# A change to a kernel

A Trainium2 kernel in raw Bass for eight cores. Each change is traced through the code before it is run; then its result is given, and at the end why.

## The inputs

From the reference program:

~~~python
D_MODEL = 1024
BATCH = 2
SEQ = 8192
DEPTH = 1
HEAD_DIM = 64
N_Q_HEADS = D_MODEL // HEAD_DIM
N_KV_HEADS = N_Q_HEADS // 8
GROUP = N_Q_HEADS // N_KV_HEADS
WINDOW = 128
BLOCK = 128
ATTN_WIDTH = N_Q_HEADS * HEAD_DIM
KV_WIDTH = N_KV_HEADS * HEAD_DIM
CONV_WIDTH = D_MODEL
CONV_K = 3
N_BRANCH = 2
D_FF = -(-8 * D_MODEL // (3 * 256)) * 256
IN_WIDTH = ATTN_WIDTH + 2 * KV_WIDTH + 3 * CONV_WIDTH + N_BRANCH * D_MODEL
N_MOD = 6
EPS = 1e-6
kernel_name = "hybrid_swa_sink_shortconv_gated_merge_adaln_block"
def setup_inputs(seed: int = 0) -> dict:
    key = jax.random.key(seed)
    ks = jax.random.split(key, 16)
    f32 = jnp.float32
    nrm = lambda k, shape, s: jax.random.normal(k, shape, f32) * s
    return {
        "x": nrm(ks[0], (BATCH, SEQ, D_MODEL), 1.0),
        "c": nrm(ks[1], (BATCH, D_MODEL), 1.0),
        "w_ada": nrm(ks[2], (DEPTH, D_MODEL, N_MOD * D_MODEL), D_MODEL ** -0.5),
        "b_ada": nrm(ks[3], (DEPTH, N_MOD * D_MODEL), 0.02),
        "g_mix": 1.0 + nrm(ks[4], (DEPTH, D_MODEL), 0.02),
        "w_in": nrm(ks[5], (DEPTH, D_MODEL, IN_WIDTH), D_MODEL ** -0.5),
        "b_in": nrm(ks[6], (DEPTH, IN_WIDTH), 0.02),
        "sinks": nrm(ks[7], (DEPTH, N_Q_HEADS), 0.5),
        "conv_w": nrm(ks[8], (DEPTH, CONV_K, CONV_WIDTH), CONV_K ** -0.5),
        "w_out": nrm(ks[9], (DEPTH, D_MODEL, D_MODEL), D_MODEL ** -0.5),
        "g_ffn": 1.0 + nrm(ks[10], (DEPTH, D_MODEL), 0.02),
        "w_ffn_in": nrm(ks[11], (DEPTH, D_MODEL, 2 * D_FF), D_MODEL ** -0.5),
        "w_ffn_out": nrm(ks[12], (DEPTH, D_FF, D_MODEL), D_FF ** -0.5),
        "g_final": 1.0 + nrm(ks[13], (D_MODEL,), 0.02),
    }
~~~

## The kernel

This version passes the check below. Parts that the changes do not touch are left out, as marked.

~~~python
import contextlib
import numpy as np
import concourse.bass as bass
import concourse.mybir as mybir
from concourse.bass_utils import run_bass_kernel_spmd
F32 = mybir.dt.float32
BF16 = mybir.dt.bfloat16
AF = mybir.ActivationFunctionType
ALU = mybir.AluOpType
AX = mybir.AxisListType
D = 1024
NT = 2048
NTH = NT + 128
DFF = 2816
NFC = 22
FGROUPS = [list(range(0, 8)), list(range(8, 15)), list(range(15, 22))]
NZ = 50
EPS = 1e-6
NCORES = 8
CW = 410
NCST = 163
class Op:
    __slots__ = ("eng", "fns", "deps", "cost", "prio", "dma", "nbytes", "idx", "sem", "value", "need",
                 "start", "end", "clock", "left", "users", "lat")
class Prog:
    ENGS = ("pe", "act", "dve", "pool", "sp")
    WINDOW = 0.25
    def __init__(self):
        self.ops = []
        self.segs = {}
        self.prio = 0.0
        self.sem_prev = {}
    def _touch(self, space, lo, hi):
        segs = self.segs.setdefault(space, [])
        out = []
        i = 0
        n = len(segs)
        a, b = 0, n
        while a < b:
            m = (a + b) // 2
            if segs[m][1] <= lo:
                a = m + 1
            else:
                b = m
        i = a
        pos = lo
        new = []
        j = i
        while j < n and segs[j][0] < hi:
            s = segs[j]
            if s[0] > pos:
                g = [pos, s[0], None, []]
                new.append(g)
                out.append(g)
                pos = s[0]
            if s[0] < pos:
                new.append([s[0], pos, s[2], list(s[3])])
                s = [pos, s[1], s[2], s[3]]
            if s[1] > hi:
                mid = [s[0], hi, s[2], list(s[3])]
                new.append(mid)
                out.append(mid)
                new.append([hi, s[1], s[2], s[3]])
                pos = hi
            else:
                new.append(s)
                out.append(s)
                pos = s[1]
            j += 1
        if pos < hi:
            g = [pos, hi, None, []]
            new.append(g)
            out.append(g)
        segs[i:j] = new
        return out
    def op(self, eng, fns, reads=(), writes=(), cost=0.3, dma=None, nbytes=0, prio=None, after=(), lat=0.0):
        o = Op()
        o.eng, o.cost, o.dma, o.nbytes, o.lat = eng, cost, dma, nbytes, lat
        o.fns = fns if isinstance(fns, list) else [fns]
        o.idx = len(self.ops)
        o.prio = self.prio if prio is None else prio
        o.deps = {}
        o.need = False
        for iv in reads:
            for s in self._touch(*iv):
                if s[2] is not None:
                    o.deps[s[2].idx] = "raw"
                s[3].append(o)
        for iv in writes:
            for s in self._touch(*iv):
                if s[2] is not None:
                    o.deps.setdefault(s[2].idx, "waw")
                for rd in s[3]:
                    if rd is not o:
                        o.deps.setdefault(rd.idx, "war")
                s[2] = o
                s[3] = []
        for p in after:
            o.deps.setdefault(p.idx, "raw")
        if dma is not None:
            if dma in self.sem_prev:
                o.deps[self.sem_prev[dma].idx] = "raw"
            self.sem_prev[dma] = o
        o.deps.pop(o.idx, None)
        self.ops.append(o)
        return o
    def schedule(self):
        ops = self.ops
        for o in ops:
            o.users = []
        for o in ops:
            o.left = len(o.deps)
            for d in o.deps:
                ops[d].users.append(o)
# ... lines 115 to 123 left out
        while done < len(ops):
# ... lines 125 to 151 left out
            else:
                o.end = free[e]
            done += 1
            for u in o.users:
                kind = u.deps[o.idx]
                if u.eng == e and o.dma is None:
                    r = o.end if (e == "pe" or kind == "war") else o.end + 0.06
                else:
                    r = o.end + (0.25 if e == "pe" else 0.12)
                u.value = None
                if u.left == len(u.deps):
                    u.start = 0.0
                u.start = max(u.start, r)
                u.left -= 1
                if u.left == 0:
                    ready[u.eng].append(u)
        self.order = order
        return order
    def link(self):
        ops = self.ops
        for o in ops:
            for d, kind in o.deps.items():
                p = ops[d]
                if p.dma is None and o.dma is None and p.eng == o.eng and (p.eng == "pe" or kind == "war"):
                    continue
                p.need = True
# ... lines 178 to 193 left out
        total = len(ops)
# ... lines 195 to 225 left out
        self.waits = waits
    def replay(self, eng, engine, sems):
        for o in self.order[eng]:
            for s, v in self.waits[o.idx].items():
                engine.wait_ge(sems[s], v)
            ins = None
            for fn in o.fns:
                ins = fn(engine)
            if o.dma is not None:
                ins.then_inc(sems[o.dma], 16)
            elif o.need:
                ins.then_inc(sems[eng], 1)
class Buf:
    def __init__(self, nc, name, offset, n, dt):
        self.t = nc.alloc_sbuf_tensor_at(name, [128, n], dt, offset=offset)
        self.at, self.n = offset, n
        self.es = 4 if dt == F32 else 2
    def __getitem__(self, ab):
        a, b = ab
        return self.t[:, a:b]
    def iv(self, a=0, b=None):
        b = self.n if b is None else b
        return ("s", self.at + a * self.es, self.at + b * self.es)
def act_us(n, ptr=1):
    return 0.17 + 0.09 * ptr + n * 0.000833
def dve_us(n, rate=1.0, psum=False):
    return (0.21 if psum else 0.17) + n * 0.00104 / rate
def pool_us(n):
    return 0.15 + n * 0.0023
MM = 0.2158
def build_program():
    nc = bass.Bass("TRN2", target_bir_lowering=False)
    P = Prog()
    def din(name, shape):
        return nc.dram_tensor(name, list(shape), F32, kind="ExternalInput").ap()
    xt_d = din("xt", [4, 128, 4096])
# ... lines 262 to 270 left out
    mscr_d = nc.dram_tensor("mscr", [4, 4, 1024], F32, kind="Internal").ap()
    out_d = nc.dram_tensor("out", [4, 128, 4096], F32, kind="ExternalOutput").ap()
    base = 16512
    A_X = base
    A_H = A_X + 65536
    A_MG = A_H + 34816
    A_K = A_MG + 32768
    A_V = A_K + 4352
    A_WS = A_V + 4352
    A_AT = A_WS + 16384
    A_C = A_AT + 48384
    def buf(name, at, n, dt):
        return Buf(nc, name, at, n, dt)
    X = buf("xres", A_X, 16384, F32)
    H = buf("h", A_H, 8 * NTH, BF16)
    MG = buf("mg", A_MG, 16384, BF16)
    KT = buf("kT", A_K, NTH, BF16)
    VS = buf("vS", A_V, NTH, BF16)
    WS = buf("ws", A_WS, 8192, BF16)
    QT = buf("qT", A_AT, 2048, BF16)
    U = buf("u", A_AT + 4096, 2052, F32)
    CV = buf("cv", A_AT + 12320, 2048, F32)
    TA = buf("ta", A_AT + 20512, 2048, F32)
    CX = buf("cx", A_AT + 28704, 820, F32)
    TG = buf("tg", A_AT + 32000, 1024, F32)
    RD = buf("rden", A_AT + 36096, 512, F32)
    NR = buf("nrm", A_AT + 38144, 768, F32)
    PT = buf("pT", A_AT + 41216, 3072, BF16)
    VT = buf("vT", A_AT + 47360, 512, BF16)
    XH = buf("xh", A_AT, 1024, F32)
    XN0 = buf("xn0", A_AT + 12320, 4096, BF16)
    XNH = buf("xnH", A_AT + 20512, 1024, BF16)
    XN = buf("xn", A_MG + 4096, 4096, BF16)
    WA = [buf("wadaA", A_MG, 8192, BF16), buf("wadaB", A_MG + 16384, 8192, BF16)]
    MROW = buf("mrow", A_MG + 12288, 1024, F32)
    FS = buf("fws", A_AT + 12320, 8192, BF16)
    SQ = buf("sq", A_AT + 28704, 1536, F32)
    ACC = buf("acc", A_AT, 1024, F32)
    RS = buf("rs", A_AT + 4096, 2048, F32)
    SG = buf("sg", A_AT + 41216, 1536, BF16)
    FO = buf("fwo", A_WS, 8192, BF16)
    F2 = buf("fws2", A_K, 4096, BF16)
    F3 = buf("fws3", A_AT + 34848, 2048, BF16)
    at = A_C
    places = {}
    for name, n, dt in (("cst", NCST, F32), ("mask", 896, BF16), ("onesf", 128, F32), ("onesb", 64, BF16),
                        ("scf", 8, F32), ("scb", 8, BF16), ("screp", 256, BF16), ("esink", 8, F32), ("hb", NZ, F32),
                        ("modc", 48, F32), ("a1", 8, F32), ("a2", 8, F32), ("ga1", 8, F32), ("eps", 1, F32),
# ... lines 319 to 322 left out
    CST, MASK, ONESF, ONESB = places["cst"], places["mask"], places["onesf"], places["onesb"]
    SCF, SCB, SCREP, ESINK, HB = places["scf"], places["scb"], places["screp"], places["esink"], places["hb"]
    MODC, A1, A2, GA1, EPSC, MC4 = places["modc"], places["a1"], places["a2"], places["ga1"], places["eps"], places["mc4"]
    SS, RSTD, IDENT = places["ss"], places["rstd"], places["ident"]
    O_C, O_BADA, O_GMIX, O_GFFN, O_GFIN, O_BIN, O_SINK, O_CONV, O_FLAG = 0, 8, 56, 64, 72, 80, 130, 138, 162
    def cst(o, n=1):
        return CST[o, o + n]
    cst_iv = CST.iv()
    es = contextlib.ExitStack()
    with es:
        psum = es.enter_context(nc.psum_tensor("psum", [128, 4096], F32))
        def bank(b, n=1):
            return psum[:, b * 512:(b + n) * 512]
        def pv_(b, n=1):
            return ("p", b, b + n)
        banks = [0, 1, 2, 3]
        rot = [0]
        def nb():
            rot[0] += 1
            return banks[rot[0] % len(banks)]
        def h_iv(col, n):
            return [H.iv(k * NTH + col, k * NTH + col + n) for k in range(8)]
        def hk(k, col, n):
            return H[k * NTH + col, k * NTH + col + n]
        h3 = H.t[:].rearrange("p (k t) -> p k t", k=8)
        P.prio = 0
        P.op("sp", lambda e: e.dma_start(out=CST.t[:], in_=cst_d), writes=[cst_iv], dma="d_cst", cost=0.1, nbytes=83000)
        P.op("pool", lambda e: e.dma_start(out=IDENT.t[:], in_=msk_d[:, 896:1024]), writes=[IDENT.iv()], dma="d_id", cost=0.6, nbytes=65536)
        def load_x(tt, src, after=()):
            last = None
            for q in range(2):
                a = tt * 4096 + q * 2048
                last = P.op("sp", lambda e, a=a, q=q: e.dma_start(out=X[a, a + 2048], in_=src[tt, :, q * 2048:(q + 1) * 2048]),
                     writes=[X.iv(a, a + 2048)], dma=f"d_x{tt}{q}", cost=0.1, nbytes=1048576, after=after)
            return last
        load_x(0, xtok_d)
        P.op("sp", lambda e: e.dma_start(out=XH.t[:], in_=xhalo_d), writes=[XH.iv()], dma="d_xh", cost=0.1, nbytes=524288)
        def load_wada(v, st, parts=4, after=()):
            w = 8192 // parts
            out = []
            for q in range(parts):
                out.append(P.op("pool", lambda e, q=q: e.dma_start(out=st[q * w, (q + 1) * w], in_=wada_d[v, :, q * w:(q + 1) * w]),
                                writes=[st.iv(q * w, (q + 1) * w)], dma=f"d_wa{st.at}_{q}", cost=0.7, nbytes=4194304 // parts, after=after))
            return out
        load_wada(1, WA[0])
        wa_parts = load_wada(0, WA[1])
        zsrc = {}
        for zi in range(NZ):
            zsrc[zi] = (win_d, zi)
        for co in range(8):
            zsrc[NZ + co] = (wout_d, co)
        zloaded = set()
        def load_z(zi, after=()):
            if zi in zloaded or zi not in zsrc:
                return
# ... lines 378 to 390 left out
        load_x(3, xtok_d, after=(x2,))
        P.op("dve", lambda e: e.memset(EPSC.t[:], EPS), writes=[EPSC.iv()], cost=0.1)
        P.op("dve", lambda e: e.memset(ONESF.t[:], 1.0), writes=[ONESF.iv()], cost=0.2)
        P.op("dve", lambda e: e.memset(ONESB.t[:], 1.0), writes=[ONESB.iv()], cost=0.2)
        P.op("act", lambda e: e.activation(out=SCF.t[:], in_=cst(O_C, 8), func=AF.Silu), reads=[cst_iv], writes=[SCF.iv()], cost=1.5)
        P.op("dve", lambda e: e.tensor_copy(out=SCB.t[:], in_=SCF.t[:]), reads=[SCF.iv()], writes=[SCB.iv()], cost=0.17)
        P.op("dve", lambda e: e.tensor_copy(out=SCREP.t[:].rearrange("p (k n) -> p k n", k=8),
                                            in_=SCF.t[:].rearrange("p (k o) -> p k o", o=1).to_broadcast([128, 8, 32])),
             reads=[SCF.iv()], writes=[SCREP.iv()], cost=0.5)
        P.op("dve", lambda e: e.tensor_scalar(out=HB.t[:], in0=cst(O_BIN, NZ), scalar1=0.5, scalar2=None, op0=ALU.mult),
             reads=[cst_iv], writes=[HB.iv()], cost=0.2)
        P.op("act", lambda e: e.activation(out=ESINK.t[:], in_=cst(O_SINK, 8), func=AF.Exp), reads=[cst_iv], writes=[ESINK.iv()], cost=1.5)
        def rstd_of(total, n, sd):
            b = nb()
            P.op("pe", [lambda e: e.matmul(bank(b)[:, 0:n], lhsT=ONESF.t[:], rhs=total[0][total[1], total[1] + n], start=True, stop=True)],
                 reads=[ONESF.iv(), total[0].iv(total[1], total[1] + n)], writes=[pv_(b)], cost=4 * n / 2400 + 0.2)
            d, o = sd
            P.op("act", lambda e: e.activation(out=d[o, o + n], in_=bank(b)[:, 0:n], func=AF.Sqrt, bias=EPSC.t[:], scale=1.0 / D),
                 reads=[pv_(b), EPSC.iv()], writes=[d.iv(o, o + n)], cost=act_us(n))
            P.op("dve", lambda e: e.reciprocal(out=d[o + n, o + 2 * n], in_=d[o, o + n]),
                 reads=[d.iv(o, o + n)], writes=[d.iv(o + n, o + 2 * n)], cost=0.1 + n * 0.0066)
        def scaled(src, a, n, rs, hcol, eng):
            d, o = rs
            P.op(eng, lambda e: e.tensor_tensor(out=h3[:, :, hcol:hcol + n], in0=src[a, a + 8 * n].rearrange("p (k t) -> p k t", k=8),
                                                in1=d[o, o + n].rearrange("p (o t) -> p o t", o=1).to_broadcast([128, 8, n]), op=ALU.mult),
                 reads=[src.iv(a, a + 8 * n), d.iv(o, o + n)], writes=h_iv(hcol, n),
                 cost=dve_us(8 * n) if eng == "dve" else pool_us(8 * n))
        def affine(hcol, n, acol, shcol, ivs):
            for k in range(8):
                P.op("dve", lambda e, k=k: e.tensor_scalar(out=hk(k, hcol, n), in0=hk(k, hcol, n), scalar1=acol[:, k:k + 1],
                                                           scalar2=shcol[:, k:k + 1], op0=ALU.mult, op1=ALU.add),
                     reads=ivs + [H.iv(k * NTH + hcol, k * NTH + hcol + n)], writes=[H.iv(k * NTH + hcol, k * NTH + hcol + n)],
                     cost=dve_us(n, 4))
        def stats(src, a, nblk, s0, out):
            for i in range(nblk):
                P.op("act", lambda e, i=i: e.activation(out=out[i * 1024, (i + 1) * 1024], in_=src[a + i * 1024, a + (i + 1) * 1024],
                                                        func=AF.Square, accum_out=SS[s0 + i, s0 + i + 1]),
                     reads=[src.iv(a + i * 1024, a + (i + 1) * 1024)], writes=[out.iv(i * 1024, (i + 1) * 1024), SS.iv(s0 + i, s0 + i + 1)],
                     cost=1.24)
        def roots(s0, n):
            P.op("act", lambda e: e.activation(out=RSTD[s0, s0 + n], in_=SS[s0, s0 + n], func=AF.Sqrt, bias=EPSC.t[:], scale=1.0 / D),
                 reads=[SS.iv(s0, s0 + n), EPSC.iv()], writes=[RSTD.iv(s0, s0 + n)], cost=1.6)
            P.op("dve", lambda e: e.reciprocal(out=RSTD[s0, s0 + n], in_=RSTD[s0, s0 + n]),
                 reads=[RSTD.iv(s0, s0 + n)], writes=[RSTD.iv(s0, s0 + n)], cost=0.16)
        def scale(src, a, nblk, s0, out, engs):
            for i in range(nblk):
                io = dict(reads=[src.iv(a + i * 1024, a + (i + 1) * 1024), RSTD.iv(s0 + i, s0 + i + 1)],
                          writes=[out.iv(i * 1024, (i + 1) * 1024)])
                if engs[i] == "act":
                    P.op("act", lambda e, i=i: e.activation(out=out[i * 1024, (i + 1) * 1024], in_=src[a + i * 1024, a + (i + 1) * 1024],
                                                            func=AF.Copy, scale=RSTD[s0 + i, s0 + i + 1]), cost=1.15, **io)
                else:
                    P.op("dve", lambda e, i=i: e.tensor_scalar(out=out[i * 1024, (i + 1) * 1024], in0=src[a + i * 1024, a + (i + 1) * 1024],
                                                               scalar1=RSTD[s0 + i, s0 + i + 1], scalar2=None, op0=ALU.mult), cost=0.75, **io)
        def turn(xn, nblk, hcol, bks, engs):
            n = nblk * 128
            per = 1024 // n
            for g in range(8 // per):
                b = bks[g] if bks else nb()
                tp = bank(b).bitcast(BF16)
                P.op("pe", [lambda e, j=j, i=i, g=g, tp=tp: e.transpose(tp[:, j * n + i * 128:j * n + (i + 1) * 128],
                                                                 xn[i * 1024 + (g * per + j) * 128, i * 1024 + (g * per + j + 1) * 128],
                                                                 IDENT.t[:]) for j in range(per) for i in range(nblk)],
                     reads=[xn.iv(), IDENT.iv()], writes=[pv_(b)], cost=0.105 * per * nblk)
                for j in range(per):
                    k = g * per + j
                    io = dict(reads=[pv_(b), A1.iv(), MODC.iv(0, 8)], writes=[H.iv(k * NTH + hcol, k * NTH + hcol + n)])
                    src = tp[:, j * n:(j + 1) * n]
                    if engs[g % len(engs)] == "act":
                        P.op("act", lambda e, k=k, src=src: e.activation(out=hk(k, hcol, n), in_=src, func=AF.Identity,
                                                                         bias=MODC[k, k + 1], scale=A1[k, k + 1]), cost=act_us(n), **io)
                    else:
                        P.op("dve", lambda e, k=k, src=src: e.tensor_scalar(out=hk(k, hcol, n), in0=src, scalar1=A1[k, k + 1],
                                                                            scalar2=MODC[k, k + 1], op0=ALU.mult, op1=ALU.add),
                             cost=dve_us(n, 1, True), **io)
        def prep(tt):
            stats(X, tt * 4096, 4, 1 + 4 * tt, XN)
            roots(1 + 4 * tt, 4)
            scale(X, tt * 4096, 4, 1 + 4 * tt, XN, ("act", "dve", "act", "dve"))
        def turned(tt):
            turn(XN, 4, 128 + 512 * tt, None, ("dve",))
        stats(X, 0, 4, 1, XN0)
        stats(XH, 0, 1, 0, XNH)
        roots(0, 5)
        scale(X, 0, 4, 1, XN0, ("dve", "act", "dve", "dve"))
        scale(XH, 0, 1, 0, XNH, ("act",))
        def mods_cols(v, st, half):
            b = nb()
            for k in range(8):
                P.op("pe", [lambda e, k=k, j=j: e.matmul(bank(b)[:, j:j + 1], lhsT=st[k * 1024 + j * 128, k * 1024 + (j + 1) * 128],
                                                         rhs=SCB[k, k + 1], start=(k == 0 and j == 0), stop=(k == 7 and j == 7),
                                                         skip_group_check=True) for j in range(8)],
                     reads=[st.iv(k * 1024, (k + 1) * 1024), SCB.iv()], writes=[pv_(b)], cost=0.8)
            P.op("dve", lambda e: e.tensor_tensor(out=MODC[v * 8, v * 8 + 8], in0=bank(b)[:, 0:8], in1=cst(O_BADA + 8 * v, 8), op=ALU.add),
                 reads=[pv_(b), cst_iv], writes=[MODC.iv(v * 8, v * 8 + 8)], cost=0.2)
        mods_cols(1, WA[0], 0)
        P.op("dve", lambda e: e.scalar_tensor_tensor(out=A1.t[:], in0=MODC[8, 16], scalar=1.0, in1=cst(O_GMIX, 8), op0=ALU.add, op1=ALU.mult),
             reads=[MODC.iv(8, 16), cst_iv], writes=[A1.iv()], cost=0.2)
        mods_cols(0, WA[1], 0)
        turn(XN0, 4, 128, (4, 5, 6, 7), ("dve", "act"))
        turn(XNH, 1, 0, None, ("act", "dve"))
        uses = {zi: 4 for zi in range(NZ + 8)}
        for zi in [0, 1] + [2 + 6 * c + which for c in range(8) for which in (2, 3)]:
            uses[zi] = 5
        def used(zi):
            uses[zi] -= 1
            if uses[zi] == 0:
                load_z(zi + 8)
        def group(zi, col, n):
# ... lines 500 to 505 left out
            return b
        def bias(zi):
            return cst(O_BIN + zi)
        def k_tile(col, n):
# ... lines 510 to 524 left out
        def k_v(tt):
            k_tile(128 + 512 * tt, 512)
            v_tile(128 + 512 * tt, 512)
        def ZB(c, which):
            return 2 + 6 * c + which
        Q_, GA_, CX_, CC_, CB_, GC_ = range(6)
        marks = []
# ... lines 532 to 592 left out
        def kbs(s):
            return [kb for kb in (2 * s - 1, 2 * s) if kb <= 15]
# ... lines 595 to 620 left out
        def pv(c, s, o):
            def part(kb, bk, c0, w, p0, start):
                out = []
                for den in (0, 256):
# ... lines 625 to 631 left out
            def ivs(kb):
                return [VS.iv((kb + 1) * 128, (kb + 2) * 128), ONESB.iv(), PT.iv(o, o + 1024)]
# ... lines 634 to 658 left out
        def merge(c, i):
            a = 256 * i
            no = (i % 3) * 256
            m0 = c * 2048 + a
            P.op("pool", lambda e: e.tensor_tensor(out=MG[m0, m0 + 256], in0=NR[no, no + 256], in1=CV[a, a + 256], op=ALU.add),
                 reads=[NR.iv(no, no + 256), CV.iv(a, a + 256)], writes=[MG.iv(m0, m0 + 256)], cost=pool_us(256))
        def mods_rows(slot, v):
            load_wada(v, WA[1], 2, after=(marks[-1],))
            for hf in range(2):
                b = nb()
                P.op("pe", [lambda e, i=i, q=q, b=b, hf=hf: e.matmul(bank(b)[32 * q:32 * q + 32, :], lhsT=SCREP[(4 * i + q) * 32, (4 * i + q + 1) * 32],
                                                         rhs=WA[1][(4 * i + q) * 1024 + hf * 512, (4 * i + q) * 1024 + hf * 512 + 512],
                                                         start=(i == 0), stop=(i == 1), skip_group_check=True, tile_position=(0, 32 * q))
                            for i in range(2) for q in range(4)],
                     reads=[WA[1].iv(), SCREP.iv()], writes=[pv_(b)], cost=0.8)
                P.op("act", lambda e, hf=hf, b=b: e.activation(out=MROW[hf * 512, hf * 512 + 512], in_=bank(b), func=AF.Copy),
                     reads=[pv_(b)], writes=[MROW.iv(hf * 512, hf * 512 + 512)], cost=act_us(512, 0))
            dv = ("d", slot, slot + 1)
            P.op("sp", lambda e: e.dma_start(out=mscr_d[slot], in_=MROW.t[0:128:32, :]), reads=[MROW.iv()], writes=[dv],
                 dma="d_mr", cost=0.1, nbytes=16384)
            mo = slot * 32
            P.op("sp", lambda e: e.dma_start(out=MC4[mo, mo + 32].rearrange("p (q j) -> p q j", q=4),
                                             in_=mscr_d[slot].rearrange("q (j p) -> p q j", p=128),
                                             allow_slow_non_contiguous=True),
                 reads=[dv], writes=[MC4.iv(mo, mo + 32)], dma="d_mc", cost=0.1, nbytes=600000)
            P.op("dve", lambda e: e.tensor_reduce(out=MODC[v * 8, v * 8 + 8], in_=MC4[mo, mo + 32].rearrange("p (q j) -> p j q", q=4),
                                                  axis=AX.X, op=ALU.add),
                 reads=[MC4.iv(mo, mo + 32)], writes=[MODC.iv(v * 8, v * 8 + 8)], cost=0.2)
            P.op("dve", lambda e: e.tensor_tensor(out=MODC[v * 8, v * 8 + 8], in0=MODC[v * 8, v * 8 + 8], in1=cst(O_BADA + 8 * v, 8), op=ALU.add),
                 reads=[MODC.iv(v * 8, v * 8 + 8), cst_iv], writes=[MODC.iv(v * 8, v * 8 + 8)], cost=0.2)
            if v == 4:
                P.op("dve", lambda e: e.scalar_tensor_tensor(out=A2.t[:], in0=MODC[32, 40], scalar=1.0, in1=cst(O_GFFN, 8),
                                                             op0=ALU.add, op1=ALU.mult),
                     reads=[MODC.iv(32, 40), cst_iv], writes=[A2.iv()], cost=0.2)
            if v == 2:
                P.op("dve", lambda e: e.tensor_scalar(out=GA1.t[:], in0=MODC[16, 24], scalar1=0.5, scalar2=None, op0=ALU.mult),
                     reads=[MODC.iv(16, 24)], writes=[GA1.iv()], cost=0.2)
        pos = [100.0]
        def step_pos(n=1):
            pos[0] += n
            P.prio = pos[0]
# ... lines 700 to 708 left out
        def attn(c, s):
            o = scores(c, s)
            pv(c, s, o)
        for c in range(8):
            conv_done.clear()
            if c == 0:
# ... lines 715 to 718 left out
                for t in range(4):
# ... lines 720 to 727 left out
                    if t > 0:
                        seq += conv[max(2, cut[t - 1]):cut[t]]
                seq += conv[cut[3]:cut[4]]
            else:
                seq = [lambda t=t: q_tile(c, t) for t in range(4)] + [lambda t=t: ga_tile(c, t) for t in range(4)] + conv_seq(c, False)
            n = len(seq)
            first = n - 18
            steps = 0
            for i, f in enumerate(seq):
                step_pos()
                f()
                if c == 3 and i < 4:
                    load_x(i, xt_d, after=(marks[-1],))
                if c in (1, 2) and i == 2:
                    mods_rows(2 * (c - 1), (3, 4, 2, 5)[2 * (c - 1)])
                if c in (1, 2) and i == 14:
                    mods_rows(2 * (c - 1) + 1, (3, 4, 2, 5)[2 * (c - 1) + 1])
                if i >= first and steps < 9 and (i - first) % 2 == 1:
                    attn(c, steps)
                    steps += 1
            while steps < 9:
                attn(c, steps)
                steps += 1
            assert not pending
        def xi(tt, co, lo=0, n=512):
            a = (tt * 8 + co) * 512 + lo
            return a, a + n
        sqn = [0]
        def square_add(tt, co, lo, n, acc, addeng):
            a0, a1 = xi(tt, co, lo, n)
            if co == 0:
                P.op("act", lambda e: e.activation(out=ACC[acc, acc + n], in_=X[a0, a1], func=AF.Square),
                     reads=[X.iv(a0, a1)], writes=[ACC.iv(acc, acc + n)], cost=act_us(n, 0))
                return
            o = (sqn[0] % 3) * 512
            sqn[0] += 1
            P.op("act", lambda e: e.activation(out=SQ[o, o + n], in_=X[a0, a1], func=AF.Square),
                 reads=[X.iv(a0, a1)], writes=[SQ.iv(o, o + n)], cost=act_us(n, 0))
            P.op(addeng, lambda e: e.tensor_tensor(out=ACC[acc, acc + n], in0=ACC[acc, acc + n], in1=SQ[o, o + n], op=ALU.add),
                 reads=[ACC.iv(acc, acc + n), SQ.iv(o, o + n)], writes=[ACC.iv(acc, acc + n)],
                 cost=pool_us(n) if addeng == "pool" else dve_us(n))
        def w_out(tt, co):
            zi = NZ + co
            s = zi % 8
            b = nb()
            P.op("pe", [lambda e, c=c: e.matmul(bank(b), lhsT=WS[s * 1024 + c * 128, s * 1024 + (c + 1) * 128],
                                                rhs=MG[c * 2048 + tt * 512, c * 2048 + (tt + 1) * 512], start=(c == 0), stop=(c == 7))
                        for c in range(8)],
                 reads=[WS.iv(s * 1024, (s + 1) * 1024)] + [MG.iv(c * 2048 + tt * 512, c * 2048 + (tt + 1) * 512) for c in range(8)],
                 writes=[pv_(b)], cost=8 * MM)
            a0, a1 = xi(tt, co)
            P.op("dve", lambda e: e.scalar_tensor_tensor(out=X[a0, a1], in0=bank(b), scalar=GA1[co, co + 1], in1=X[a0, a1],
                                                         op0=ALU.mult, op1=ALU.add),
                 reads=[pv_(b), GA1.iv(), X.iv(a0, a1)], writes=[X.iv(a0, a1)], cost=dve_us(512, 1, True))
            square_add(tt, co, 0, 512, (tt % 2) * 512, "pool")
        def second_norm(tt):
            ro = (tt % 2) * 1024
            rstd_of((ACC, (tt % 2) * 512), 512, (RS, ro))
            P.prio = pos[0] + 9
            for k in range(8):
                a = tt * 4096 + k * 512
                P.op("dve", lambda e, a=a, k=k: e.tensor_tensor(out=hk(k, 128 + 512 * tt, 512), in0=X[a, a + 512], in1=RS[ro + 512, ro + 1024], op=ALU.mult),
                     reads=[X.iv(a, a + 512), RS.iv(ro + 512, ro + 1024)], writes=[H.iv(k * NTH + 128 + 512 * tt, k * NTH + 640 + 512 * tt)],
                     cost=dve_us(512))
            affine(128 + 512 * tt, 512, A2.t, MODC[24, 32], [A2.iv(), MODC.iv(24, 32)])
        floaded = set()
        sgn = [0]
        def fslot(zi):
            if zi < LASTZ + 8:
                return FS, zi % 8 * 1024
            i = zi - LASTZ - 8
            return (F2, i * 1024) if i < 4 else (F3, (i - 4) * 1024)
        LASTZ = 2 * FGROUPS[2][0]
        def load_f(zi):
            if zi in floaded or zi >= 2 * NFC:
                return
            floaded.add(zi)
            w, o = fslot(zi)
            P.op("pool", lambda e: e.dma_start(out=w[o, o + 1024], in_=wfi_d[zi]),
                 writes=[w.iv(o, o + 1024)], dma=f"d_f{w.at}_{o}", cost=0.6, nbytes=524288)
        def load_fo(jl, j):
            P.op("pool", lambda e: e.dma_start(out=FO[jl * 1024, (jl + 1) * 1024], in_=wfo_d[j]),
                 writes=[FO.iv(jl * 1024, (jl + 1) * 1024)], dma=f"d_fo{jl}", cost=0.6, nbytes=524288)
        def ff_in(j, jl, tt):
            bs = []
            for z in (2 * j, 2 * j + 1):
                w, wo = fslot(z)
                b = nb()
                bs.append(b)
                P.op("pe", [lambda e, k=k, w=w, wo=wo, b=b: e.matmul(bank(b), lhsT=w[wo + k * 128, wo + (k + 1) * 128],
                                                                     rhs=hk(k, 128 + tt * 512, 512), start=(k == 0), stop=(k == 7)) for k in range(8)],
                     reads=[w.iv(wo, wo + 1024)] + h_iv(128 + tt * 512, 512), writes=[pv_(b)], cost=8 * MM)
            o = (sgn[0] % 3) * 512
            sgn[0] += 1
            P.op("act", lambda e: e.activation(out=SG[o, o + 512], in_=bank(bs[0]), func=AF.Silu),
                 reads=[pv_(bs[0])], writes=[SG.iv(o, o + 512)], cost=act_us(512, 0))
            m0 = jl * 2048 + tt * 512
            P.op("dve", lambda e: e.tensor_tensor(out=MG[m0, m0 + 512], in0=bank(bs[1]), in1=SG[o, o + 512], op=ALU.mult),
                 reads=[pv_(bs[1]), SG.iv(o, o + 512)], writes=[MG.iv(m0, m0 + 512)], cost=dve_us(512, 1, True))
        def ff_out(nj, tt, co, lo, n):
            b = nb()
            P.op("pe", [lambda e, jl=jl: e.matmul(bank(b)[:, 0:n], lhsT=FO[jl * 1024 + co * 128, jl * 1024 + (co + 1) * 128],
                                                  rhs=MG[jl * 2048 + tt * 512 + lo, jl * 2048 + tt * 512 + lo + n],
                                                  start=(jl == 0), stop=(jl == nj - 1)) for jl in range(nj)],
                 reads=[FO.iv(jl * 1024 + co * 128, jl * 1024 + (co + 1) * 128) for jl in range(nj)]
                 + [MG.iv(jl * 2048 + tt * 512 + lo, jl * 2048 + tt * 512 + lo + n) for jl in range(nj)],
                 writes=[pv_(b)], cost=nj * max(n / 2400 + 0.0025, 0.1))
            a0, a1 = xi(tt, co, lo, n)
            P.op("dve", lambda e: e.scalar_tensor_tensor(out=X[a0, a1], in0=bank(b)[:, 0:n], scalar=MODC[40 + co, 41 + co], in1=X[a0, a1],
                                                         op0=ALU.mult, op1=ALU.add),
                 reads=[pv_(b), MODC.iv(40, 48), X.iv(a0, a1)], writes=[X.iv(a0, a1)], cost=dve_us(n, 1, True))
        outs = []
        def finish_tile(tt, lo, n, i):
            ro = (i % 2) * 1024
            rstd_of((ACC, (i % 2) * 512), n, (RS, ro))
            for co in range(8):
                a0, a1 = xi(tt, co, lo, n)
                P.op("dve", lambda e, co=co, a0=a0, a1=a1: e.scalar_tensor_tensor(
                        out=X[a0, a1], in0=X[a0, a1], scalar=cst(O_GFIN + co), in1=RS[ro + n, ro + 2 * n], op0=ALU.mult, op1=ALU.mult),
                     reads=[X.iv(a0, a1), RS.iv(ro + n, ro + 2 * n), cst_iv], writes=[X.iv(a0, a1)], cost=dve_us(n))
                if co % 2 == 1:
                    s = f"d_o{co // 2}"
                    src = X[tt * 4096 + (co - 1) * 512, tt * 4096 + (co + 1) * 512].rearrange("p (k t) -> p k t", k=2)[:, :, lo:lo + n]
                    dst = out_d[tt, :, (co - 1) * 512:(co + 1) * 512].rearrange("p (k t) -> p k t", k=2)[:, :, lo:lo + n]
                    P.op("sp", lambda e, src=src, dst=dst: e.dma_start(out=dst, in_=src),
                         reads=[X.iv(*xi(tt, co - 1, lo, n)), X.iv(*xi(tt, co, lo, n))], writes=[("o", tt * 100 + co * 10 + lo // 256, tt * 100 + co * 10 + lo // 256 + 1)],
                         dma=s, cost=0.1, nbytes=n * 1024)
        banks[:] = [4, 5, 6, 7, 0, 1, 2, 3]
        rot[0] = -1
        for z in range(6):
            load_f(z)
        for what, tt in (("w", 0), ("w", 1), ("w", 2), ("f", 0), ("w", 3), ("f", 1), ("f", 2), ("f", 3)):
            if what == "w":
                for co in range(8):
                    step_pos()
                    w_out(tt, co)
                second_norm(tt)
            else:
                for j in range(3):
                    step_pos(2)
                    ff_in(j, j, tt)
        for G, js in enumerate(FGROUPS):
            last = G == len(FGROUPS) - 1
            nj = len(js)
            if last:
                for j in js:
                    load_f(2 * j)
                    load_f(2 * j + 1)
            else:
                for j in js[3 if G == 0 else 0:]:
                    load_f(2 * j)
                    load_f(2 * j + 1)
                    for tt in range(4):
                        step_pos(2)
                        ff_in(j, js.index(j), tt)
            for jl, j in enumerate(js):
                load_fo(jl, j)
            tiles = [(tt, 0, 512) for tt in range(4)] if not last else [(0, 0, 512), (1, 0, 512), (2, 0, 512), (3, 0, 256), (3, 256, 256)]
            for i, (tt, lo, n) in enumerate(tiles):
                if last and lo == 0:
                    for jl, j in enumerate(js):
                        step_pos(2)
                        ff_in(j, jl, tt)
                for co in range(8):
                    step_pos()
                    ff_out(nj, tt, co, lo, n)
                    if last:
                        square_add(tt, co, lo, n, (i % 2) * 512, "pool" if i < len(tiles) - 1 else "dve")
                if last:
                    P.prio = pos[0] + (6 if i < len(tiles) - 2 else 3)
                    finish_tile(tt, lo, n, i)
        P.schedule()
        P.link()
        sems = {}
        for s in list(Prog.ENGS) + sorted(P.dma_cnt):
            sems[s] = es.enter_context(nc.semaphore("s_" + s))
        block = es.enter_context(nc.Block())
        @block.tensor
        def _(eng):
            P.replay("pe", eng, sems)
        @block.scalar
        def _(eng):
            P.replay("act", eng, sems)
        @block.vector
        def _(eng):
            P.replay("dve", eng, sems)
        @block.gpsimd
        def _(eng):
            P.replay("pool", eng, sems)
        @block.sync
        def _(eng):
            P.replay("sp", eng, sems)
            for i in range(4):
                eng.wait_ge(sems[f"d_o{i}"], P.dma_cnt[f"d_o{i}"])
    return nc, P
def _col(vec, nchunks):
    return np.asarray(vec, np.float32).reshape(nchunks, 128).T
def prepare_inputs(x, c, w_ada, b_ada, g_mix, w_in, b_in, sinks, conv_w, w_out, g_ffn, w_ffn_in, w_ffn_out, g_final):
    f32 = np.float32
# ... lines 927 to 976 left out
        cst = np.concatenate([_col(c[b], 8), _col(b_ada, 48), _col(g_mix, 8), _col(g_ffn, 8), _col(g_final, 8), b_in[cols].T,
                              sink_col, convw_col, flag], axis=1)
        msk = np.concatenate([cur, prev, cur, prev, zero if first else prev, cur, prev, eye], axis=1)
        in_maps.append(dict(xt=xt, xtok=xtok, xhalo=xhalo, cst=np.ascontiguousarray(cst.astype(f32)), msk=np.ascontiguousarray(msk),
                            w_ada_l=w_ada_l, w_in_l=w_in_l, w_out_l=w_out_l, w_fi_l=w_fi_l, w_fo_l=w_fo_l))
    return in_maps
_CACHE = {}
# ... lines 984 to 995 left out
~~~

## The check

Each version is built for the chip and then run in the instruction-level simulator with its race detector on. The run must end, and the outputs must be finite and agree with the reference within bounds. A version can fail by a data race, a semaphore race, a deadlock, NaN or inf, wrong values, a read of memory that it has not written, or a refusal by the build. The simulator fills memory that was never written with NaN and refuses most reads of bytes that still belong to an earlier tile. The race detector takes semaphore waits and drains, with what follows from them, as order. Queue order serves between TensorE's matmuls and transposes, except in the row-tile case below; on another engine it does not order a compute instruction's write after an earlier compute instruction's read, whatever the distance. It also counts as data races, when nothing orders them, two engines on one PSUM bank and 32-partition quadrant, reads included; two matmuls from different row tiles of one tiling mode into one bank and quadrant; and two Pool instructions in which different Q7 cores both read or both write the same 16 partitions, the cores being counted from each operand's start partition. A wait on an engine's compute instruction covers its earlier compute instructions. Most reads of SBUF or PSUM bytes last written under another tensor's name are refused, padding included.

## Change 1, to the kernel above

~~~diff
--- before.py
+++ after.py
@@ -30,6 +30,7 @@
         self.segs = {}
         self.prio = 0.0
         self.sem_prev = {}
+        self.last = {}
     def _touch(self, space, lo, hi):
         segs = self.segs.setdefault(space, [])
         out = []
@@ -102,6 +103,7 @@
                 o.deps[self.sem_prev[dma].idx] = "raw"
             self.sem_prev[dma] = o
         o.deps.pop(o.idx, None)
+        self.last[eng] = o
         self.ops.append(o)
         return o
     def schedule(self):
@@ -161,7 +163,7 @@
                 u.value = None
                 if u.left == len(u.deps):
                     u.start = 0.0
-                u.start = max(u.start, r)
+                u.start = max(u.start, r + u.lat)
                 u.left -= 1
                 if u.left == 0:
                     ready[u.eng].append(u)
@@ -348,19 +350,19 @@
         P.prio = 0
         P.op("sp", lambda e: e.dma_start(out=CST.t[:], in_=cst_d), writes=[cst_iv], dma="d_cst", cost=0.1, nbytes=83000)
         P.op("pool", lambda e: e.dma_start(out=IDENT.t[:], in_=msk_d[:, 896:1024]), writes=[IDENT.iv()], dma="d_id", cost=0.6, nbytes=65536)
-        def load_x(tt, src, after=()):
+        def load_x(tt, src, after=(), only=None):
             last = None
-            for q in range(2):
+            for q in range(2) if only is None else (only,):
                 a = tt * 4096 + q * 2048
                 last = P.op("sp", lambda e, a=a, q=q: e.dma_start(out=X[a, a + 2048], in_=src[tt, :, q * 2048:(q + 1) * 2048]),
                      writes=[X.iv(a, a + 2048)], dma=f"d_x{tt}{q}", cost=0.1, nbytes=1048576, after=after)
             return last
         load_x(0, xtok_d)
         P.op("sp", lambda e: e.dma_start(out=XH.t[:], in_=xhalo_d), writes=[XH.iv()], dma="d_xh", cost=0.1, nbytes=524288)
-        def load_wada(v, st, parts=4, after=()):
+        def load_wada(v, st, parts=4, after=(), only=None):
             w = 8192 // parts
             out = []
-            for q in range(parts):
+            for q in range(parts) if only is None else (only,):
                 out.append(P.op("pool", lambda e, q=q: e.dma_start(out=st[q * w, (q + 1) * w], in_=wada_d[v, :, q * w:(q + 1) * w]),
                                 writes=[st.iv(q * w, (q + 1) * w)], dma=f"d_wa{st.at}_{q}", cost=0.7, nbytes=4194304 // parts, after=after))
             return out
@@ -400,10 +402,10 @@
         P.op("dve", lambda e: e.tensor_scalar(out=HB.t[:], in0=cst(O_BIN, NZ), scalar1=0.5, scalar2=None, op0=ALU.mult),
              reads=[cst_iv], writes=[HB.iv()], cost=0.2)
         P.op("act", lambda e: e.activation(out=ESINK.t[:], in_=cst(O_SINK, 8), func=AF.Exp), reads=[cst_iv], writes=[ESINK.iv()], cost=1.5)
-        def rstd_of(total, n, sd):
+        def rstd_of(total, n, sd, slack=1.5):
             b = nb()
             P.op("pe", [lambda e: e.matmul(bank(b)[:, 0:n], lhsT=ONESF.t[:], rhs=total[0][total[1], total[1] + n], start=True, stop=True)],
-                 reads=[ONESF.iv(), total[0].iv(total[1], total[1] + n)], writes=[pv_(b)], cost=4 * n / 2400 + 0.2)
+                 reads=[ONESF.iv(), total[0].iv(total[1], total[1] + n)], writes=[pv_(b)], cost=4 * n / 2400 + 0.2, lat=slack)
             d, o = sd
             P.op("act", lambda e: e.activation(out=d[o, o + n], in_=bank(b)[:, 0:n], func=AF.Sqrt, bias=EPSC.t[:], scale=1.0 / D),
                  reads=[pv_(b), EPSC.iv()], writes=[d.iv(o, o + n)], cost=act_us(n))
@@ -421,8 +423,15 @@
                                                            scalar2=shcol[:, k:k + 1], op0=ALU.mult, op1=ALU.add),
                      reads=ivs + [H.iv(k * NTH + hcol, k * NTH + hcol + n)], writes=[H.iv(k * NTH + hcol, k * NTH + hcol + n)],
                      cost=dve_us(n, 4))
-        def stats(src, a, nblk, s0, out):
+        def stats(src, a, nblk, s0, out, engs=("act",)):
             for i in range(nblk):
+                if engs[i % len(engs)] == "dve":
+                    P.op("dve", lambda e, i=i: e.scalar_tensor_tensor(out=out[i * 1024, (i + 1) * 1024], in0=src[a + i * 1024, a + (i + 1) * 1024],
+                                                                      scalar=1.0, in1=src[a + i * 1024, a + (i + 1) * 1024], op0=ALU.mult,
+                                                                      op1=ALU.mult, accum_out=SS[s0 + i, s0 + i + 1]),
+                         reads=[src.iv(a + i * 1024, a + (i + 1) * 1024)],
+                         writes=[out.iv(i * 1024, (i + 1) * 1024), SS.iv(s0 + i, s0 + i + 1)], cost=1.3)
+                    continue
                 P.op("act", lambda e, i=i: e.activation(out=out[i * 1024, (i + 1) * 1024], in_=src[a + i * 1024, a + (i + 1) * 1024],
                                                         func=AF.Square, accum_out=SS[s0 + i, s0 + i + 1]),
                      reads=[src.iv(a + i * 1024, a + (i + 1) * 1024)], writes=[out.iv(i * 1024, (i + 1) * 1024), SS.iv(s0 + i, s0 + i + 1)],
@@ -462,11 +471,11 @@
                     else:
                         P.op("dve", lambda e, k=k, src=src: e.tensor_scalar(out=hk(k, hcol, n), in0=src, scalar1=A1[k, k + 1],
                                                                             scalar2=MODC[k, k + 1], op0=ALU.mult, op1=ALU.add),
-                             cost=dve_us(n, 1, True), **io)
+                             cost=0.1 + n * 0.00073, **io)
         def prep(tt):
-            stats(X, tt * 4096, 4, 1 + 4 * tt, XN)
+            stats(X, tt * 4096, 4, 1 + 4 * tt, XN, ("act", "dve") if tt == 1 else ("act", "act", "act", "dve"))
             roots(1 + 4 * tt, 4)
-            scale(X, tt * 4096, 4, 1 + 4 * tt, XN, ("act", "dve", "act", "dve"))
+            scale(X, tt * 4096, 4, 1 + 4 * tt, XN, ("dve",) * 4 if tt == 1 else ("dve", "act", "dve", "dve"))
         def turned(tt):
             turn(XN, 4, 128 + 512 * tt, None, ("dve",))
         stats(X, 0, 4, 1, XN0)
@@ -488,7 +497,7 @@
              reads=[MODC.iv(8, 16), cst_iv], writes=[A1.iv()], cost=0.2)
         mods_cols(0, WA[1], 0)
         turn(XN0, 4, 128, (4, 5, 6, 7), ("dve", "act"))
-        turn(XNH, 1, 0, None, ("act", "dve"))
+        turn(XNH, 1, 0, None, ("dve",))
         uses = {zi: 4 for zi in range(NZ + 8)}
         for zi in [0, 1] + [2 + 6 * c + which for c in range(8) for which in (2, 3)]:
             uses[zi] = 5
@@ -663,7 +672,6 @@
             P.op("pool", lambda e: e.tensor_tensor(out=MG[m0, m0 + 256], in0=NR[no, no + 256], in1=CV[a, a + 256], op=ALU.add),
                  reads=[NR.iv(no, no + 256), CV.iv(a, a + 256)], writes=[MG.iv(m0, m0 + 256)], cost=pool_us(256))
         def mods_rows(slot, v):
-            load_wada(v, WA[1], 2, after=(marks[-1],))
             for hf in range(2):
                 b = nb()
                 P.op("pe", [lambda e, i=i, q=q, b=b, hf=hf: e.matmul(bank(b)[32 * q:32 * q + 32, :], lhsT=SCREP[(4 * i + q) * 32, (4 * i + q + 1) * 32],
@@ -736,12 +744,15 @@
             for i, f in enumerate(seq):
                 step_pos()
                 f()
-                if c == 3 and i < 4:
-                    load_x(i, xt_d, after=(marks[-1],))
-                if c in (1, 2) and i == 2:
-                    mods_rows(2 * (c - 1), (3, 4, 2, 5)[2 * (c - 1)])
-                if c in (1, 2) and i == 14:
-                    mods_rows(2 * (c - 1) + 1, (3, 4, 2, 5)[2 * (c - 1) + 1])
+                at = (c - 1) * n + i
+                if c in (1, 2, 3):
+                    m, r = divmod(at - 1, 19)
+                    if 0 <= m < 4 and r % 3 == 0 and r < 12:
+                        load_wada((3, 4, 2, 5)[m], WA[1], 4, after=(P.last["act"],), only=r // 3)
+                    if 0 <= m < 4 and r == 15:
+                        mods_rows(m, (3, 4, 2, 5)[m])
+                if c in (4, 5) and i % 6 == 2 and i < 24:
+                    load_x((c - 4) * 2 + i // 12, xt_d, after=(P.last["act"],), only=i // 6 % 2)
                 if i >= first and steps < 9 and (i - first) % 2 == 1:
                     attn(c, steps)
                     steps += 1
@@ -789,7 +800,11 @@
                 P.op("dve", lambda e, a=a, k=k: e.tensor_tensor(out=hk(k, 128 + 512 * tt, 512), in0=X[a, a + 512], in1=RS[ro + 512, ro + 1024], op=ALU.mult),
                      reads=[X.iv(a, a + 512), RS.iv(ro + 512, ro + 1024)], writes=[H.iv(k * NTH + 128 + 512 * tt, k * NTH + 640 + 512 * tt)],
                      cost=dve_us(512))
-            affine(128 + 512 * tt, 512, A2.t, MODC[24, 32], [A2.iv(), MODC.iv(24, 32)])
+            for k in range(8):
+                iv = H.iv(k * NTH + 128 + 512 * tt, k * NTH + 640 + 512 * tt)
+                P.op("act", lambda e, k=k: e.activation(out=hk(k, 128 + 512 * tt, 512), in_=hk(k, 128 + 512 * tt, 512), func=AF.Identity,
+                                                        bias=MODC[24 + k, 25 + k], scale=A2[k, k + 1]),
+                     reads=[iv, A2.iv(), MODC.iv(24, 32)], writes=[iv], cost=act_us(512))
         floaded = set()
         sgn = [0]
         def fslot(zi):
@@ -837,14 +852,21 @@
                                                          op0=ALU.mult, op1=ALU.add),
                  reads=[pv_(b), MODC.iv(40, 48), X.iv(a0, a1)], writes=[X.iv(a0, a1)], cost=dve_us(n, 1, True))
         outs = []
-        def finish_tile(tt, lo, n, i):
+        def finish_tile(tt, lo, n, i, on_dve=()):
             ro = (i % 2) * 1024
             rstd_of((ACC, (i % 2) * 512), n, (RS, ro))
             for co in range(8):
                 a0, a1 = xi(tt, co, lo, n)
-                P.op("dve", lambda e, co=co, a0=a0, a1=a1: e.scalar_tensor_tensor(
-                        out=X[a0, a1], in0=X[a0, a1], scalar=cst(O_GFIN + co), in1=RS[ro + n, ro + 2 * n], op0=ALU.mult, op1=ALU.mult),
-                     reads=[X.iv(a0, a1), RS.iv(ro + n, ro + 2 * n), cst_iv], writes=[X.iv(a0, a1)], cost=dve_us(n))
+                rs = RS[ro + n, ro + 2 * n]
+                io = dict(reads=[X.iv(a0, a1), RS.iv(ro + n, ro + 2 * n), cst_iv], writes=[X.iv(a0, a1)])
+                if n == 512 or co in on_dve:
+                    P.op("dve", lambda e, co=co, a0=a0, a1=a1: e.scalar_tensor_tensor(
+                            out=X[a0, a1], in0=X[a0, a1], scalar=cst(O_GFIN + co), in1=rs, op0=ALU.mult, op1=ALU.mult), cost=dve_us(n), **io)
+                else:
+                    P.op("act", lambda e, co=co, a0=a0, a1=a1: e.activation(out=X[a0, a1], in_=X[a0, a1], func=AF.Copy, scale=cst(O_GFIN + co)),
+                         reads=[X.iv(a0, a1), cst_iv], writes=[X.iv(a0, a1)], cost=act_us(n), prio=P.prio - 8)
+                    P.op("pool", lambda e, a0=a0, a1=a1: e.tensor_tensor(out=X[a0, a1], in0=X[a0, a1], in1=rs, op=ALU.mult),
+                         cost=pool_us(n), **io)
                 if co % 2 == 1:
                     s = f"d_o{co // 2}"
                     src = X[tt * 4096 + (co - 1) * 512, tt * 4096 + (co + 1) * 512].rearrange("p (k t) -> p k t", k=2)[:, :, lo:lo + n]
@@ -854,7 +876,7 @@
                          dma=s, cost=0.1, nbytes=n * 1024)
         banks[:] = [4, 5, 6, 7, 0, 1, 2, 3]
         rot[0] = -1
-        for z in range(6):
+        for z in range(8):
             load_f(z)
         for what, tt in (("w", 0), ("w", 1), ("w", 2), ("f", 0), ("w", 3), ("f", 1), ("f", 2), ("f", 3)):
             if what == "w":
@@ -863,7 +885,7 @@
                     w_out(tt, co)
                 second_norm(tt)
             else:
-                for j in range(3):
+                for j in range(4):
                     step_pos(2)
                     ff_in(j, j, tt)
         for G, js in enumerate(FGROUPS):
@@ -874,7 +896,7 @@
                     load_f(2 * j)
                     load_f(2 * j + 1)
             else:
-                for j in js[3 if G == 0 else 0:]:
+                for j in js[4 if G == 0 else 0:]:
                     load_f(2 * j)
                     load_f(2 * j + 1)
                     for tt in range(4):
@@ -882,20 +904,31 @@
                         ff_in(j, js.index(j), tt)
             for jl, j in enumerate(js):
                 load_fo(jl, j)
-            tiles = [(tt, 0, 512) for tt in range(4)] if not last else [(0, 0, 512), (1, 0, 512), (2, 0, 512), (3, 0, 256), (3, 256, 256)]
-            for i, (tt, lo, n) in enumerate(tiles):
-                if last and lo == 0:
-                    for jl, j in enumerate(js):
-                        step_pos(2)
-                        ff_in(j, jl, tt)
-                for co in range(8):
+            def out_of(i, tt, lo, n, cos, end):
+                for co in cos:
                     step_pos()
                     ff_out(nj, tt, co, lo, n)
                     if last:
-                        square_add(tt, co, lo, n, (i % 2) * 512, "pool" if i < len(tiles) - 1 else "dve")
-                if last:
-                    P.prio = pos[0] + (6 if i < len(tiles) - 2 else 3)
-                    finish_tile(tt, lo, n, i)
+                        square_add(tt, co, lo, n, (i % 2) * 512, "pool" if not end or co < 4 else "dve")
+                if last and cos[-1] == 7:
+                    P.prio = pos[0] + (14 if n == 512 else 20)
+                    finish_tile(tt, lo, n, i, (2, 3, 4, 5, 6) if end else ())
+            def in_of(tt, part):
+                for j in part:
+                    step_pos(2)
+                    ff_in(j, js.index(j), tt)
+            every = list(range(8))
+            if not last:
+                for tt in range(4):
+                    out_of(tt, tt, 0, 512, every, False)
+                continue
+            in_of(0, js)
+            for tt in range(1, 4):
+                in_of(tt, js[:1])
+                out_of(tt - 1, tt - 1, 0, 512, every, False)
+                in_of(tt, js[1:])
+            out_of(3, 3, 0, 256, every, False)
+            out_of(4, 3, 256, 256, every, True)
         P.schedule()
         P.link()
         sems = {}
~~~

### Trace

**Step 1. The hunks.**
- `self.last[eng] = o` records the latest op per engine. `r + u.lat` changes only schedule estimates.
- `load_x` and `load_wada` gain `only`, with the same semaphore names.
- `rstd_of` gets `lat`.
- `stats` may use DVE with `accum_out` into SS. `prep` shares work differently, and the halo `turn` is all DVE.
- `mods_rows` loses its load. Loads of WA[1] and calls of `mods_rows` are spread by `at` over c = 1, 2, 3.
- `load_x(xt)` moves to c = 4, 5.
- `second_norm` does its affine on ACT.
- `finish_tile` splits tiles with n = 256 over ACT, Pool and DVE.
- Eight `load_f` and four `j` come early (FS slots 6 and 7, MG chunk 3).
- The last group's tiles are reordered.

**Step 2. The tracker.** Does `self.last` give a backward or self edge? It is set after the op is built, and `after=(P.last["act"],)` names an earlier op. `o.deps.setdefault(p.idx, "raw")` adds a backward edge. Dependencies follow emission order, so they stay acyclic. `o.lat` is always set. Reordering alone therefore cannot lose a tracked hazard that `link` turns into a wait, but emission order itself must be right.

**Step 3. DVE stats.** `out` is bf16 XN, both inputs are the same fp32 X slice, and `accum_out` is an SS column. The writes list names XN and SS. `roots` reads SS on ACT, so raw edges cover both writers. Both SBUF inputs start at partition 0. Closed.

**Step 4. WA[1] loads.** With `parts=4`, w = 2048 elements, and q = 0..3 covers 8192. Loads for m come at at-1 = 19m + 0, 3, 6, 9, and `mods_rows(m)` at 19m + 15. The next load is at 19m + 19, emitted after the reading matmuls. At at = 0, `divmod(-1, 19)` gives m = -1, which is refused. All four vectors need at = 73, so 3n must exceed 73.

**Step 5. The value of n.** `conv_seq` is left out, so its length must be inferred. The printed lines give four `q_tile` and four `ga_tile`. `uses` is 5 for `which in (2, 3)` (CX_, CC_) and 4 for CB_ and GC_. CW = 410 gives 5 × 410 = 2050 columns. That makes 5+5+4+4 = 18 projection tiles, which agrees with `first = n - 18`, the point after the eight q and ga tiles. If each entry is one tile, n = 26. Then 3n = 78, which fits four periods of 19. Extra entries for taps cannot be excluded.

**Step 6. Where each vector lands with n = 26.** `mods_rows` is emitted at at = 16 (c=1, i=16), 35 (c=2, i=9), 54 (c=3, i=2) and 73 (c=3, i=21). Before the change all four were in c = 1 and 2. Loads for m = 3 come at c=3, i = 6, 9, 12, 15.

**Step 7. Which bytes those writes own.** WA[1] is A_MG+16384 to A_MG+32768. MG has 4096 bytes per c, so that is chunks 4..7, first written in c = 4. The loads are safe. MROW is at A_MG+12288 with 1024 fp32, so it ends at A_MG+16384. That is exactly MG chunk 3: `m0 = c * 2048 + a` with c = 3 starts at byte 12288.

**Step 8. Have merges of c = 3 been emitted before i = 21?** With first = 8, `attn(3, steps)` runs at i = 9, 11, 13, 15, 17, 19, which is six steps before i = 21. The `mods_rows` call stands before `attn` in the same trip. Merges read `NR[no, no+256]` with `no = (i % 3) * 256`, which is only three slots. Six attention steps complete about five 256-query blocks, so at least the first ones should already be merged for the slots to turn over. The exact trip is in left-out lines. The convolution is also at its 14th of 18 entries, so its early columns should be ready.

**Step 9. The effect.** At at = 73, ACT's `MROW[hf * 512, hf * 512 + 512]` covers all of MG chunk 3. `_touch` records waw against the merges, so the detector sees an ordered overwrite and no race. Later merges restore only the later columns. `w_out` reads `MG[c * 2048 + tt * 512, ...]` for c = 3 and finds fp32 bytes read as bf16 in the early columns. The m = 2 call at i = 2 precedes every merge of c = 3, so it is harmless.

**Step 10. Finite or not?** Every even bf16 element is the low half of an fp32 matmul sum, so its exponent field is nearly random. About one in 256 has exponent 255. Some 256 low halves in 512 columns, over four distinct partition groups, give around four NaN or inf patterns. Other elements near 1e38 overflow when squared. NaN or inf reaches X and the output, which goes beyond a mere deviation.

**Step 11. If n were at least 30.** Then 73 - 2n is at most 13 and first is at least 12. The call would precede or coincide with the first attention trip, ahead of its merges, and no damage would follow. The finding rests on n below 30.

**Step 12. X reload and FFN slots.** The loads at c = 4, 5 use i = 2, 8, 14, 20, giving tile (c-4)·2 + i//12 and half i//6 % 2. All eight halves are covered, before `w_out`. Early z = 0..7 fill FS slots 0..7. `ff_in(3, 3, 0)` writes MG chunk 3 columns 0..511 after `w_out(0)` has read them, while `w_out(3)` reads 1536 and up. The last group's 14 weights occupy eight FS, four F2 and two F3 slots, all distinct. F3 starts at 34848, where SQ ends (28704 + 6144).

**Step 13. ACT affine and the final tile.** The affine reads MODC 24..31 and A2 under listed intervals, and bias and scale are [128,1] fp32. In `finish_tile` the ACT copy and the Pool multiply of X are chained by raw on the same interval. `on_dve` columns take the fused DVE form. Pool touches SBUF only, over the same partitions. The PSUM bank is read by ACT alone in `rstd_of`. ACC and RS alternate by i % 2 with war edges.

**Step 14. Weighing.** The one serious fault is the fourth `mods_rows`, which writes MROW over merged MG chunk 3 in c = 3. It is ordered, so no race or deadlock precedes it. Its result should be NaN or inf, with finite wrong values as the weaker possibility. The uncertainty is the unseen length of `conv_seq`; at 30 or more entries in all, the version would be expected to pass.

Verdict before the run: it produces NaN or inf (chance of passing: 30 in 100).

### Result

The version read memory that it had not written, or went out of bounds.

~~~text
RuntimeError: Attempt to read data for sbuf tensor mg_45 (id: 8) accessed memory that's potentially conflicting with
  - mrow_65 (line 242, 
~~~

## Trying a fix

Step 9 found it: the fourth `mods_rows` writes `MROW` over merged columns of MG chunk 3, so `mrow_65` owns bytes that `mg_45` (id 8) reads. The text is cut after "line 242," in the `mrow_65` entry. A repair must give `MROW` bytes idle through c = 3; X tile 0 is.

~~~diff
--- before.py
+++ after.py
@@ -305,5 +305,5 @@
     XN = buf("xn", A_MG + 4096, 4096, BF16)
     WA = [buf("wadaA", A_MG, 8192, BF16), buf("wadaB", A_MG + 16384, 8192, BF16)]
-    MROW = buf("mrow", A_MG + 12288, 1024, F32)
+    MROW = buf("mrow", A_X + 8192, 1024, F32)
     FS = buf("fws", A_AT + 12320, 8192, BF16)
     SQ = buf("sq", A_AT + 28704, 1536, F32)
~~~

`MROW` now takes bytes 8192 to 12288 of X. The printed stats and scaling of tile 0 read them early; the second half of that tile is reloaded at c = 4, i = 8, after the last `mods_rows`, and tracked intervals order both. No space is added. The risks are an unseen reader of X between these points, and a second fault in the reordered tail that the refusal hid. Both look small. Chance of passing: 84 in 100.

The patched version passed the check.

The pass confirms that moving `MROW` off MG removes the refused read; nothing ran on a chip, and the other hunks were not tested alone. The patch cures the fault and keeps the spread calls. It adds an order: the `load_x` of that half tile now also waits for the last `MROW` read. "A repair must give `MROW` bytes idle through c = 3" is too strong: the fourth `mods_rows` could precede the merges. That it is the fourth call follows from the pass: `ff_out` needs the vector v = 5, which the printed code makes only at at = 73, so n is at least 25. The third call then comes no later than i = 4 of c = 3, before `first`.

## Why change 1 failed

The rule that decides the case is the checker's own: most reads of SBUF or PSUM bytes last written under another tensor's name are refused, this read of MG among them. `_touch` orders the overwrite as waw, so no race shows. Before the change all four `mods_rows` ran in c = 1 and 2, ahead of any merge of c = 3. By the code a chip would be harmed too (not run): the merged values are gone, and the matmul would take fp32 bytes as bf16.

The trace in hindsight. The outcome forecast was wrong, though steps 7 to 9 had found the cause.

Step 10 is false in its ending: "NaN or inf reaches X and the output". The simulator refused the `mg` read itself, so no such value was reported. Step 14 repeats this in "Its result should be NaN or inf".

Steps 5, 6 and 8 rested on left-out lines for n = 26 and for the merge trips. The failing run settles the doubt of step 11: some merge did precede the overwrite. It does not fix n. The patched version's pass fits this cause.

To carry over. When a change delays the use of a scratch buffer that aliases a larger one, recount the last trip that writes it against the first write of the aliased chunk. When such a read follows, look first at the checker's refusal by tensor name, before the values.
